# A change to a kernel

A Trainium2 kernel in raw Bass. Each change is traced through the code before it is run; then its result is given, and at the end why.

## The inputs

From the reference program:

~~~python
D_MODEL = 1024
BATCH = 1
SEQ = 512
DEPTH = 1
N_MIXERS = 4
MIX_WIDTH = 256
HEAD_DIM = 64
N_HEADS = 4
NORM_EPS = 1e-6
NEG_INF = -1e30
GDN_CONV = 4
GDN_CHUNK = 64
SG_CHUNK = 128
SG_GROUPS = 4
SG_GROUP_DIM = MIX_WIDTH // SG_GROUPS
RWKV_DECAY_RANK = 64
RWKV_A_RANK = 64
RWKV_GN_EPS = 64e-5
RW_WIDTH = 3 * MIX_WIDTH + RWKV_DECAY_RANK + RWKV_A_RANK
NSA_KV_DIM = HEAD_DIM
NSA_CMP_LEN = 32
NSA_CMP_STRIDE = 16
NSA_CMP_RATIO = NSA_CMP_LEN // NSA_CMP_STRIDE
NSA_CMP_HIDDEN = 64
NSA_SEL_BLOCK = 64
NSA_N_SEL = 8
NSA_FORCE_BONUS = 1e4
NSA_WINDOW = 256
NSA_Q_BLOCK = 128
NSA_SEL_Q_BLOCK = 64
IN_SPLITS = (
    3 * MIX_WIDTH,
    N_HEADS,
    N_HEADS,
    MIX_WIDTH,
    MIX_WIDTH,
    MIX_WIDTH,
    MIX_WIDTH,
    RW_WIDTH,
    MIX_WIDTH,
    MIX_WIDTH,
    6 * NSA_KV_DIM,
    3 * N_HEADS,
    MIX_WIDTH,
    N_MIXERS * D_MODEL,
)
IN_OFFSETS = tuple(sum(IN_SPLITS[: i + 1]) for i in range(len(IN_SPLITS) - 1))
D_IN = sum(IN_SPLITS)
DEPTH_2 = 2
def setup_inputs(seed=0):
    out = dict(first_inputs(seed))
    for name, value in second_inputs(seed + 1).items():
        if name != "x":
            out[name + "_2"] = value
    return out
def setup_inputs(seed=0):
    import zlib
    import numpy as np
    out = dict(_drawn_inputs(seed))
    spreads = {}
    factors = {'sg_ln_gain': 4.47,
     'sg_ln_bias': 8.0,
     'sg_b_s': 3.12,
     'rw_w_up': 5.35,
     'rw_a0': 5.534,
     'rw_k_k': 4.156,
     'rw_k_a': 4.079,
     'rw_gn_bias': 8.0,
     'nsa_cmp_pos': 6.628,
     'norm_mix_g_2': 8.0,
     'norm_mlp_g_2': 2.785,
     'qk_gain_a_2': 8.0,
     'lambda_a_2': 6.512,
     'subln_g_a_2': 8.0,
     'qk_gain_b_2': 8.0,
     'gate_bias_2': 8.0}
    for name, (base, spread) in spreads.items():
        noise = np.random.default_rng([zlib.crc32(name.encode()), seed]).standard_normal(out[name].shape)
        drawn = base * np.exp(spread * noise) if base else spread * noise
        out[name] = jnp.asarray(drawn.astype(out[name].dtype))
    for name, factor in factors.items():
        out[name] = (out[name] * factor).astype(out[name].dtype)
    return out
~~~

## The kernel

This version passes the check below. Parts that the changes do not touch are left out, as marked.

~~~python
# ... lines 1 to 3 stand in the diff
import concourse.mybir as mybir
from concourse.alu_op_type import AluOpType as ALU
ACT = mybir.ActivationFunctionType
F32 = mybir.dt.float32
F32R = mybir.dt.float32r
I32 = mybir.dt.int32
AX_X = mybir.AxisListType.X
P = 128
T = 512
D = 1024
NT = T // P
ND = D // P
H = 4
E = 64
MIX = 256
EPS = 1e-6
NEG = -1e30
QKV0, A0, B0, Z0, U0, V0, SZ0 = 0, 768, 772, 776, 1032, 1288, 1544
RW0, RWZ0, NQ0, NKV0, NG0, NZ0, MERGE0 = 1800, 2696, 2952, 3208, 3592, 3604, 3860
TM_VS, TM_VW, TM_NG, TM_NZ, NS_W = 0, 64, 128, 140, 396
RING = 3
SLOT = 4096
STOP = None
LN_AND_EXP = "natural_log_exp_and_others"
class Signal:
# ... lines 29 to 33 left out
    def one(self):
        self.count += 1
        return self.sem, 1
    def dma(self):
        self.count += 16
        return self.sem, 16
    def at(self, k):
        assert k > 0
        return self.sem, self.base + k
# ... lines 43 to 50 left out
    def all_of_stage(self, k):
        return self.sem, self.base + k
    def all(self):
        return self.sem, self.count
class Stop(Exception):
    pass
def columns(w, lo, n, k0=0, nk=None):
    v = w.rearrange("(k p) c -> p k c", p=P)
    return v[:, k0:(v.shape[1] if nk is None else k0 + nk), lo:lo + n]
# ... lines 60 to 67 stand in the diff
            own = [(columns(a["w_branch"][0, 2 * half + i], c * P, P), (2 * ND + 2 * i) * P) for i in range(2)]
            plan.append((("merge", c, half), gates + own))
    for c in range(2):
        plan.append((("out", c), [(columns(a["w_out"][0], c * 512, 512), 0)]))
    for l in range(2):
# ... lines 73 to 86 left out
        for c in range(2):
            plan.append((("out", l, c), [(columns(a["w_out_2"][l], c * 512, 512), 0)]))
        for r in range(4):
            for c in range(2):
                plan.append((("up", l, 2 * r + c), [(columns(a["w_mlp_up_2"][l], (2 * r + c) * 512, 512), 0)]))
# ... lines 92 to 99 stand in the diff
        self.ring = nc.alloc_sbuf_tensor("weight_ring", [P, RING, SLOT], F32)
        self.lo = nc.alloc_sbuf_tensor_at("weight_ring_lo", [P, RING, SLOT], F32R, offset=at)
        self.hi = None
        self.landed = [Signal(nc, f"weights_landed_{s}") for s in range(RING)]
        self.released = []
        self.plan = weight_plan(arrays)
# ... lines 106 to 114 stand in the diff
        self.next_hi = self.next_lo = 0
        self.need = []
        count = [0] * RING
        for n, (_, parts) in enumerate(self.plan):
            count[n % RING] += 16 * len(parts)
            self.need.append(count[n % RING])
    def take(self, pe, key, width):
        n = self.number[key]
        pe.wait_ge(self.landed[n % RING].sem, self.need[n])
        s = self.ring[:, n % RING, :]
        return s[:, 0:SLOT // width * width].rearrange("p (k c) -> p k c", c=width)
    def piece(self, q):
        m, j = q // PIECES_OF_CHUNK, q % PIECES_OF_CHUNK
        n, width = self.in_parts[m], self.widths[m]
# ... lines 129 to 132 left out
    def split_hi(self, act):
        n, m, (w, hi, _) = self.piece(self.next_hi)
        if self.next_hi % PIECES_OF_CHUNK == 0:
            act.wait_ge(self.landed[n % RING].sem, self.need[n])
# ... lines 137 to 139 left out
        act.activation(hi, w, ACT.Copy).then_inc(self.hi_done, 1)
        self.next_hi += 1
    def split_lo(self, dve):
        n, m, (w, hi, lo) = self.piece(self.next_lo)
        dve.wait_ge(self.hi_done, self.next_lo + 1)
        dve.tensor_tensor(lo, w, hi.bitcast(F32), ALU.subtract).then_inc(self.lo_done, 1)
        self.next_lo += 1
    def pieces_until(self, key, ahead):
        n = self.number[key]
        m = self.in_parts.index(n)
        more = m + 1 < len(self.in_parts) and self.in_parts[m + 1] == n + 1
        return PIECES_OF_CHUNK * (m + 1) + (ahead if more else 0)
    def parts(self, key):
        n = self.number[key]
        m = self.in_parts.index(n)
        width = self.widths[m]
        view = lambda s: s[:, 0:ND * width].rearrange("p (k c) -> p k c", c=width)
        return view(self.hi[self.hi_slot[m]][:]), view(self.lo[:, n % RING, :])
    def wait_parts(self, pe, key, k):
        m = self.in_parts.index(self.number[key])
        if k % (ND // PIECES_OF_CHUNK) == 0:
            pe.wait_ge(self.lo_done, PIECES_OF_CHUNK * m + k * PIECES_OF_CHUNK // ND + 1)
    def release(self, signal):
        self.released.append((signal, signal.count))
    def feed(self, sp):
        limit = len(self.plan) if self.limit is None else self.limit
        while self.loaded < min(limit, len(self.released) + RING):
# ... lines 167 to 172 left out
            for view, offset, *among in self.plan[n][1]:
                _, k, c = view.shape
                if among:
                    dst = self.ring[:, n % RING, 0:k * among[0]].rearrange("p (k c) -> p k c", c=among[0])
                    dst = dst[:, :, offset:offset + c]
                else:
                    dst = self.ring[:, n % RING, offset:offset + k * c].rearrange("p (k c) -> p k c", c=c)
# ... lines 180 to 182 left out
ARENA = 31488
# ... lines 184 to 192 left out
PAR_SPLIT = PAR["c_2"]
# ... lines 194 to 196 left out
        self.scores = Signal(nc, "scores_done")
# ... lines 198 to 204 left out
class Normalisation:
    def __init__(self, kernel, gain, shift, rs, dst, by_class=False):
        self.gain, self.shift, self.rs, self.dst, self.xT, self.by_class = gain, shift, rs, dst, kernel.xT, by_class
        self.scaled, self.shifted = kernel.scaled, kernel.shifted
    def vector(self, dve):
        from_ = (lambda v: v.rearrange("p (m c) -> p c m", c=NT)) if self.by_class else (lambda v: v)
        to = (lambda v: v.rearrange("p (c m) -> p c m", c=NT)) if self.by_class else (lambda v: v)
        for k in range(ND):
            dve.scalar_tensor_tensor(to(self.dst[:, k, :]), from_(self.xT[:, k, :]), self.gain(k), from_(self.rs),
                                     ALU.mult, ALU.mult).then_inc(*self.scaled.one())
    def scalar(self, act):
        if self.shift is not None:
            for k in range(ND):
                act.wait_ge(*self.scaled.at(k + 1))
                act.activation(self.dst[:, k, :], self.dst[:, k, :], ACT.Identity, bias=self.shift(k))\
                   .then_inc(*self.shifted.one())
    def ready(self, k):
# ... lines 222 to 229 stand in the diff
        self.nc, self.a, self.out = nc, arrays, out
        Signal.everyone = []
        self.w = Weights(nc, arrays)
        self.bank = [nc.alloc_psum_tensor(f"bank{b}", [P, 512], F32) for b in range(8)]
# ... lines 234 to 236 left out
        self.hT = sb("hT", [P, ND, T])
        self.ident = sb("ident", [P, P])
        self.ones = sb("ones", [P, P])
        self.par = sb("par", [P, PAR_N])
        at = (nc.sbuf_base + 31) // 32 * 32
        self.arena = sb("arena", [P, ARENA])
        def part(name, shape, offset):
            return nc.alloc_sbuf_tensor_at(name, [P] + shape, F32R, offset=offset)
        self.split_h = [part("h_hi", [ND, T], at + 4 * H_HI_AT), part("h_lo", [ND, T], h_at)]
        self.split_u = [part(f"hidden_{p}", [ND, T], at + 4 * (SPLIT_AT + j * ND * T)) for j, p in
                        enumerate(("hi", "lo"))]
# ... lines 248 to 253 stand in the diff
        self.mm_done = Signal(nc, "mm_done")
        self.evac_act = Signal(nc, "evac_act")
        self.evac_dve = Signal(nc, "evac_dve")
        self.act_order = Signal(nc, "act_order")
        self.dve_order = Signal(nc, "dve_order")
        self.pool_order = Signal(nc, "pool_order")
        self.act_ready = Signal(nc, "act_ready")
        self.dve_ready = Signal(nc, "dve_ready")
        self.pool_ready = Signal(nc, "pool_ready")
        self.stored = Signal(nc, "stored")
        self.moved = Signal(nc, "near_values_moved")
        self.scaled = Signal(nc, "norm_scaled")
        self.shifted = Signal(nc, "norm_shifted")
# ... lines 267 to 274 left out
    def sb(self, name, shape, dt=F32):
# ... lines 276 to 286 left out
    def end_stage(self, name):
# ... lines 288 to 292 left out
                def _(sp):
                    for s in self.w.landed:
                        sp.wait_ge(*s.all())
            raise Stop
    def order(self, eng, signal):
        def seq(ins):
            ins.then_inc(*signal.one())
            eng.wait_ge(*signal.all())
        return seq
    def load(self):
# ... lines 303 to 306 left out
        with nc.Block() as block:
            @block.gpsimd
            def _(pool):
                seq = self.order(pool, self.pool_order)
                pool.memset(self.ones[:], 1.0).then_inc(*self.pool_order.one())
                seq(pool.memset(self.ident[:], 0.0))
                pool.affine_select(out=self.ident[:], in_=self.ident[:], compare_op=ALU.not_equal, fill=1.0,
                                   base=0, pattern=[[-1, P]], channel_multiplier=1).then_inc(*self.pool_ready.one())
# ... lines 315 to 331 left out
            def _(dve):
                for k in range(ND):
                    dve.wait_ge(*self.mm_done.at(k + 1))
                    dve.tensor_copy(self.xT[:, k, :], self.bank[k][:]).then_inc(*self.evac_dve.one())
                dve.wait_ge(*self.mm_done.at(ND + 1))
                dve.tensor_copy(self.par[:], self.bank[0][:, 0:PAR_N]).then_inc(*self.evac_dve.one())
            @block.scalar
            def _(act):
                for name, n in PAR_ROWS:
                    c0 = PAR[name]
                    half, r = (0, c0) if c0 < PAR_SPLIT else (1, c0 - PAR_SPLIT)
# ... lines 343 to 345 left out
                    act.dma_start(rows[r:r + n, half, :], v.rearrange("(r q) -> r q", q=P))\
                       .then_inc(*self.params_landed.dma())
            @block.sync
            def _(sp):
                sp.dma_start(x_tm, a["x"][0].rearrange("(i p) d -> p i d", p=P)).then_inc(*self.x_landed.dma())
                self.w.feed(sp)
        self.top = keep
        self.end_stage("load")
    def rms(self, name, gain, shift=None, by_class=False):
# ... lines 355 to 358 left out
        self.norm = Normalisation(self, gain, shift, rs, self.hT, by_class)
        with nc.Block() as block:
            @block.scalar
            def _(act):
                act.preload_act_table_set(LN_AND_EXP)
                for k in range(ND):
                    if k >= 2:
                        act.wait_ge(*self.mm_done.at(k - 1))
                    act.activation(sq[:, k % 2, :], self.xT[:, k, :], ACT.Square).then_inc(*self.act_ready.one())
# ... lines 368 to 370 left out
                act.activation(rs, rs, ACT.Exp, scale=-0.5).then_inc(*self.act_ready.one())
            @block.tensor
            def _(pe):
                for k in range(ND):
                    pe.wait_ge(*self.act_ready.at(k + 1))
                    pe.matmul(self.bank[0][:], self.ones[:], sq[:, k % 2, :], start=k == 0,
                              stop=k == ND - 1).then_inc(*self.mm_done.one())
            @block.vector
            def _(dve):
                dve.wait_ge(*self.mm_done.at(ND))
                dve.tensor_scalar(rs, self.bank[0][:], 1.0 / D, EPS, ALU.mult, ALU.add)\
                   .then_inc(*self.dve_ready.one())
                if by_class:
                    dve.wait_ge(*self.act_ready.at(ND + 1))
                    self.norm.vector(dve)
            @block.sync
            def _(sp):
# ... lines 388 to 442 stand in the diff
        self.z_gdn = self.take(NT, MIX)
        self.z_rw = self.take(NT, MIX)
        self.qkvT = self.take(6, T + 3)
        self.rwT = self.take(7, T + 1)
# ... lines 447 to 506 stand in the diff
        N = len(units)
        self.row_sum, self.row_max = self.take(N * parts), self.take(N * parts)
        row_max = self.row_max
        NROW = 3 * parts
# ... lines 511 to 524 left out
        with nc.Block() as block:
            @block.tensor
            def _(pe):
                def scores(n, u):
                    for j, part in enumerate(u["parts"]):
# ... lines 530 to 540 left out
                        ins.then_inc(*sig.scores.one())
                def turn(n, u):
                    if u.get("mix"):
                        pe.wait_ge(*sig.mixed.at(mixes[n]))
                    else:
                        pe.wait_ge(*sig.exps.at(n * parts + 1))
# ... lines 547 to 553 left out
                def sums(n, u):
# ... lines 555 to 558 left out
                    lo, hi = u["cols"]
# ... lines 560 to 566 left out
            def _(dve):
# ... lines 568 to 580 left out
                            ins = dve.tensor_tensor_reduce(row(q, m), s, part["table"], 0.125, -3e38,
                                                           ALU.add, ALU.max, row_max[:, q:q + 1])
# ... lines 583 to 585 left out
                def mix(n, u):
                    if u.get("mix"):
                        q = n * parts
                        dve.wait_ge(*sig.exps.at(q + parts))
# ... lines 590 to 598 left out
            def _(act):
                def exps(n, u):
                    act.wait_ge(*sig.maxima.at(n + 1))
                    for j, part in enumerate(u["parts"]):
                        q, m = n * parts + j, part["n"]
                        if q >= NROW:
                            act.wait_ge(*sig.turned.at((q - NROW) // parts + 1))
# ... lines 606 to 608 left out
                def copy(n, u):
# ... lines 610 to 617 left out
            def _(sp):
                self.w.feed(sp)
        self.top = keep
        self.end_stage(name)
    def sparse_attention(self):
        nc, a = self.nc, self.a
        NC = T // 16 - 1
        keep = self.top
        self.y_nsa = self.take(NT, MIX)
# ... lines 627 to 647 stand in the diff
                    act.wait_ge(*self.mm_done.at(j + 2))
                    act.activation(hidden[0:E, j, :], self.bank[1 + j][0:E, 0:NC], ACT.Gelu_apprx_tanh)\
# ... lines 650 to 683 stand in the diff
            def _(sp):
                self.w.feed(sp)
        self.top = o
        self.end_stage("nsa_compress")
        SLOPES = [2.0 ** (-8.0 * (h + 1) / H) for h in range(H)]
# ... lines 689 to 691 left out
        cmp = self.take(NT, H, NC)
        seen = self.take(NT, NC)
        gsum = self.take(H)
        with nc.Block() as block:
            @block.gpsimd
            def _(pool):
                pool.iota(dist, [[-1, T]], base=3 * P, channel_multiplier=1, allow_small_or_imprecise_dtypes=True)\
                    .then_inc(*self.pool_ready.one())
                pool.iota(seen, [[P, NT], [-16, NC]], base=-31, channel_multiplier=1,
                          allow_small_or_imprecise_dtypes=True).then_inc(*self.pool_ready.one())
                seq = seqs(pool, self.pool_order)
                pool.wait_ge(*self.dve_ready.at(1))
                pool.affine_select(out=sel, in_=sel, compare_op=ALU.is_ge, fill=NEG, base=3 * P,
                                   pattern=[[0, H], [-1, T]], channel_multiplier=1).then_inc(*self.pool_order.one())
# ... lines 706 to 714 left out
            def _(dve):
                dve.wait_ge(*self.pool_ready.at(2))
                for h in range(H):
# ... lines 718 to 721 left out
                    dve.tensor_scalar(cmp[:, :, h, :], seen, s, None, ALU.mult).then_inc(*self.dve_order.one())
                dve.wait_ge(*self.dve_order.all())
                dve.tensor_scalar(seen, seen, 0.0, None, ALU.is_ge).then_inc(*self.dve_ready.one())
            @block.sync
            def _(sp):
                self.w.feed(sp)
        self.end_stage("nsa_tables")
        units, groups = [], []
# ... lines 730 to 748 stand in the diff
                        units[-1]["mix"] = lambda dve, seq, q, rows, i=i: dve.tensor_tensor(
                            rows[0], rows[0], seen[:, i, :], ALU.mult)
                    q += 1
                def take_out(dve, seq, bank, i=i, kind=kind, g=g):
# ... lines 753 to 758 left out
                    by = gsum.unsqueeze(2).broadcast_to([P, H, E])
                    if kind == 0:
                        return dve.tensor_tensor(y, sums, by, ALU.mult)
                    part = self.scratch[:, 0:MIX].rearrange("p (h e) -> p h e", h=H)
# ... lines 763 to 771 left out
        self.top = keep + NT * MIX
# ... lines 773 to 806 left out
            def _(pool):
                pool.wait_ge(*self.params_landed.all_of_stage(48))
                pool.affine_select(out=w_rows, in_=w_rows, compare_op=ALU.is_ge, fill=0.0, base=0,
                                   pattern=[[0, H], [-1, P]], channel_multiplier=1)\
                    .then_inc(*self.pool_ready.one())
# ... lines 812 to 862 left out
            def _(sp):
                self.w.feed(sp)
        self.top = keep
        self.end_stage("sg")
    def mixer_preparation(self):
        nc, a = self.nc, self.a
        CH = 64
        self.top = self.after_mixer_inputs
# ... lines 871 to 886 left out
        qkvT, rwT = self.qkvT, self.rwT
        landed = self.params_landed
# ... lines 889 to 996 left out
            def _(sp):
                self.w.feed(sp)
        self.top = keep
        self.end_stage("prep")
    def recurrence(self, kind, take, bank, square):
        a = self.a
        gdn = kind == "gdn"
        CH = 64
# ... lines 1005 to 1010 left out
        first = 3 if gdn else 1
# ... lines 1012 to 1020 left out
        S, Sd = take(MIX), take(MIX)
# ... lines 1022 to 1043 left out
        landed = self.params_landed
# ... lines 1045 to 1266 left out
        def vector(dve):
# ... lines 1268 to 1276 left out
            for i in range(NT):
# ... lines 1278 to 1374 left out
                for c in range(2):
                    ps = slice(c * CH, (c + 1) * CH)
# ... lines 1377 to 1379 left out
                    by = dec[0:E, :].rearrange("e (h c) -> e h c", c=2)[:, :, c].unsqueeze(2)\
# ... lines 1381 to 1408 left out
    def recurrences(self):
# ... lines 1410 to 1412 left out
        blocks = [self.hT[:, j, :] for j in range(ND)] + [ring[:, 512 * j:512 * j + 512] for j in range(20)]
        squares = [ring[:, 10240 + 1024 * j:10240 + 1024 * (j + 1)].rearrange("p (i c) -> p i c", c=MIX)
                   for j in range(2)]
        def take(*dims):
            if dims == (H, P) and blocks:
                return blocks.pop().rearrange("p (h t) -> p h t", h=H)
            return self.take(*dims)
# ... lines 1420 to 1423 left out
            while running:
                running = [g for g in running if next(g, "end") != "end"]
        with nc.Block() as block:
            @block.tensor
            def _(pe):
# ... lines 1429 to 1434 stand in the diff
                side_by_side(2, dve)
        self.top = keep
        self.end_stage("rwkv")
    def split_products(self, name, tiles, inputs, norm=None):
        nc = self.nc
        NB = 8
# ... lines 1441 to 1443 left out
        for t, tile in enumerate(tiles):
            K = tile.get("K", 0)
# ... lines 1446 to 1448 left out
        chunks = {}
# ... lines 1450 to 1461 left out
        last = [n + 1 == len(pieces) or pieces[n + 1][0] > t for n, (t, _, _) in enumerate(pieces)]
        done_with = [n + 1 for n in range(len(pieces)) if last[n]]
        def emptied(t):
            which = tiles[t]["by"]
            return (self.evac_act if which == "act" else self.evac_dve).at(sum(x["by"] == which
                                                                               for x in tiles[:t + 1]))
        def empty(eng, seq, which, done, t):
            tile = tiles[t]
            if tile["by"] == which:
                eng.wait_ge(*pe_done.at(done_with[t]))
                for other in tile.get("needs", ()):
                    eng.wait_ge(*emptied(other))
                tile["empty"](eng, seq, self.bank[t % NB][:]).then_inc(*done.one())
# ... lines 1475 to 1483 left out
                        for key, width in tiles[t].get("takes", ()) if k0 == 0 else ():
# ... lines 1485 to 1526 left out
                    for _ in range(tile.get("frees", 0) if last[n] else 0):
                        self.w.release(pe_done)
            @block.sync
            def _(sp):
                self.w.feed(sp)
        self.end_stage(name)
    def by_k(self, src, parts, n=ND):
        return [(src[:, k, :], parts[0][:, k, :], parts[1][:, k, :]) for k in range(n)]
    def gated_sum(self, name, mixT, plan, inputs, norm=None):
        tiles = []
# ... lines 1537 to 1539 left out
        for c in range(ND):
            for j, (chunk, frees, gate_weights, branch, bias) in enumerate(plan(c)):
                buf = len(readers) % 2
                g, b = len(tiles), len(tiles) + 1
                tiles.append(dict(
                    by="act", weights=gate_weights, K=ND, x=self.split_h, needs=readers[-2:-1],
                    takes=[(chunk, P)] if chunk else [],
                    empty=lambda e, seq, ps, buf=buf, bias=bias: e.activation(
# ... lines 1548 to 1553 left out
                tiles.append(dict(by="dve", needs=[g] + ([b - 2] if j else []), empty=add,
                                  frees=int(frees), **branch))
# ... lines 1556 to 1558 left out
    def merge(self):
# ... lines 1560 to 1562 left out
        def plan(c):
            branches = []
            for i in range(4):
                key, j = ("merge", c, i // 2), i % 2
                branches.append((key if j == 0 else None, j == 1,
                                 lambda ch, key=key, j=j: ch[key][:, j * ND:(j + 1) * ND, :],
                                 dict(weights=lambda ch, key=key, j=j: ch[key][:, 2 * ND + 2 * j:2 * ND + 2 * j + 2, :],
                                      K=2, x=[part[:, 2 * i:2 * i + 2, :] for part in y]), 0.0))
# ... lines 1571 to 1577 left out
        tiles = []
# ... lines 1579 to 1588 left out
                tiles[-1]["takes"] = [(k_, 512)]
            if c % 4 == 3:
                tiles[-1]["frees"] = 1
# ... lines 1592 to 1610 left out
        place, above = self.take(1), self.take(3)
        dist_i = self.nc_dist
        landed = self.params_landed
# ... lines 1614 to 1700 left out
            def _(sp):
                self.w.feed(sp)
        self.top = keep
# ... lines 1704 to 1714 left out
            def _(act):
                if l == 0:
                    for k in range(ND):
                        act.activation(self.xT[:, k, :], self.hT[:, k, :], ACT.Copy).then_inc(*self.evac_act.one())
# ... lines 1719 to 1721 left out
                def copy(c):
                    dve.wait_ge(*self.mm_done.at(c + 1))
                    if c >= 2:
                        dve.wait_ge(*self.pe_ready.at(c - 1))
                    dve.tensor_copy(row[0:1, c % 2, :], self.bank[c % 2][0:1, :]).then_inc(*self.evac_dve.one())
# ... lines 1727 to 1768 left out
            def _(sp):
                self.w.feed(sp)
        self.top = keep
        self.end_stage(f"mod{l}")
    def queries_keys(self, name, chunks, norm=None):
        width = 512
        nc = self.nc
        keep = self.top
        G, NC_ = width // E, width // P
# ... lines 1778 to 1785 left out
        squared, summed, rooted, normed, emptied = (self.act_ready, self.dve_ready, self.act_order, self.evac_dve,
                                                    self.evac_act)
        h, h_first, h_split = self.split_h, self.shifted, self.pool_ready
# ... lines 1789 to 1893 left out
            def _(sp):
                self.w.feed(sp)
        self.top = keep
        self.end_stage(name)
    def values(self, name, chunks, moves=None):
        nc = self.nc
        NB = 8
        units = [(c, i) for c in range(len(chunks)) for i in range(NT)]
        h = self.split_h
        by_act = [i % 2 for _, i in units]
        def emptied(n):
            which = by_act[n]
            return (self.evac_act if which else self.evac_dve).at(sum(x == which for x in by_act[:n + 1]))
# ... lines 1907 to 2038 left out
            def _(sp):
                self.w.feed(sp)
        self.top = keep
# ... lines 2042 to 2138 left out
            def _(sp):
                self.w.feed(sp)
        self.top = keep
# ... lines 2142 to 2160 left out
        self.top = keep
        self.rms(f"rms_mlp{l}", lambda k: self.gain_f[:, k:k + 1], mod(3))
        self.mlp(l, mod(5))
        self.top = keep
# ... lines 2165 to 2170 left out
        tiles = [(r, way, c) for r in range(4) for way in ("up", "down") for c in range(ND)]
        N = len(tiles)
        NB = 8
# ... lines 2174 to 2251 left out
            def _(sp):
                self.w.feed(sp)
# ... lines 2254 to 2259 left out
            def _(pe):
                for n in range(8):
                    i, half = n // 2, n % 2
                    for k in range(4):
                        ins = pe.transpose(self.bank[n][:, k * P:(k + 1) * P],
                                           self.xT[:, 4 * half + k, i * P:(i + 1) * P], self.ident[:])
                    ins.then_inc(*self.mm_done.one())
            @block.vector
            def _(dve):
                for n in range(8):
                    dve.wait_ge(*self.mm_done.at(n + 1))
                    dve.tensor_copy(y[:, n // 2, n % 2 * 512:n % 2 * 512 + 512], self.bank[n][:])\
                       .then_inc(*self.evac_dve.one())
            @block.sync
            def _(sp):
                for i in range(NT):
                    sp.wait_ge(*self.evac_dve.at(2 * i + 2))
                    sp.dma_start(self.out[0].rearrange("(m c) d -> c m d", c=NT)[i], y[:, i, :]).then_inc(*self.stored.dma())
                sp.wait_ge(*self.stored.all())
# ... lines 2279 to 2290 left out
        self.top = self.after_ys
        self.merge()
        self.top = 0
# ... lines 2294 to 2324 left out
~~~

## The check

Each version is built for the chip and then run in the instruction-level simulator with its race detector on. The run must end, and the outputs must be finite and agree with the reference within bounds. A version can fail by a data race, a semaphore race, a deadlock, NaN or inf, wrong values, a read of memory that it has not written, or a refusal by the build. The simulator fills memory that was never written with NaN and refuses most reads of bytes that still belong to an earlier tile.

## Change 1, to the kernel above

~~~diff
--- before.py
+++ after.py
@@ -1,3 +1,4 @@
+import itertools
 import math
 import numpy as np
 import concourse.bass as bass
@@ -60,8 +61,11 @@
 def weight_plan(a):
     plan = []
     w = a["w_in"][0]
-    for lo, hi in P1_CHUNKS:
-        plan.append((("p1", lo), [(columns(w, lo, hi - lo), 0)]))
+    for name, ranges in P1_CHUNKS.items():
+        width, parts = p1_width(name), []
+        for lo, hi in ranges:
+            parts.append((columns(w, lo, hi - lo), sum(v.shape[-1] for v, *_ in parts), width))
+        plan.append((("p1", name), parts))
     for c in range(ND):
         for half in range(2):
             gates = [(columns(w, MERGE0 + (2 * half + i) * D + c * P, P), i * ND * P) for i in range(2)]
@@ -92,8 +96,12 @@
             for c in range(2):
                 plan.append((("down", l, r, c), [(columns(a["w_mlp_down_2"][l], c * 512, 512, r * ND, ND), 0)]))
     return plan
-P1_CHUNKS = [(0, 384), (384, 768), (768, 1032), (1032, 1544), (1544, 1800), (1800, 2312), (2312, 2696),
-             (2696, 2952), (2952, 3464), (3464, 3860)]
+KS0, VS0, KW0 = NKV0 + 2 * E, NKV0 + 3 * E, NKV0 + 4 * E
+P1_CHUNKS = {"qkv": [(QKV0, QKV0 + 512)], "qkv_nq": [(QKV0 + 512, A0), (NQ0, NKV0)], "rw": [(RW0, RW0 + 512)],
+             "rw_cmp": [(RW0 + 512, RWZ0), (NKV0, KS0)], "uv": [(U0, SZ0)], "zz": [(SZ0, RW0), (RWZ0, NQ0)],
+             "ab": [(A0, U0), (VS0, KW0)], "keys": [(KS0, VS0), (KW0, MERGE0)]}
+def p1_width(name):
+    return sum(hi - lo for lo, hi in P1_CHUNKS[name])
 class Weights:
     def __init__(self, nc, arrays):
         at = (nc.sbuf_base + 31) // 32 * 32
@@ -106,9 +114,13 @@
         self.loaded = 0
         self.limit = len(P1_CHUNKS)
         self.number = {key: n for n, (key, _) in enumerate(self.plan)}
-        self.in_parts = [n for n, (key, _) in enumerate(self.plan) if key[0] in ("a", "b")]
-        self.widths = [256 if self.plan[n][0][::2] == ("b", 3) else 512 for n in self.in_parts]
-        self.hi_slot = [m % (len(self.in_parts) // 2) % 2 for m in range(len(self.in_parts))]
+        self.in_parts = [n for n, (key, _) in enumerate(self.plan) if key[0] in ("p1", "a", "b")]
+        def width(key):
+            return p1_width(key[1]) if key[0] == "p1" else 256 if key[::2] == ("b", 3) else 512
+        self.widths = [width(self.plan[n][0]) for n in self.in_parts]
+        n1 = len(P1_CHUNKS)
+        per_layer = (len(self.in_parts) - n1) // 2
+        self.hi_slot = [2 + m % 2 if m < n1 else (m - n1) % per_layer % 2 for m in range(len(self.in_parts))]
         self.before = [max([j for j in range(m) if self.hi_slot[j] == self.hi_slot[m]], default=None)
                        for m in range(len(self.in_parts))]
         self.hi_done, self.lo_done = nc.alloc_semaphore("chunk_hi_done"), nc.alloc_semaphore("chunk_lo_done")
@@ -222,8 +234,12 @@
         return (self.scaled if self.shift is None else self.shifted).at(k + 1)
     def first_part(self, act, hi, k):
         act.wait_ge(*self.scaled.at(k + 1))
+        if self.shift is None:
+            return act.activation(hi, self.dst[:, k, :], ACT.Copy)
         return act.activation(hi, self.dst[:, k, :], ACT.Identity, bias=self.shift(k))
     def second_part(self, dve, hi, lo, k):
+        if self.shift is None:
+            return dve.tensor_tensor(lo, self.dst[:, k, :], hi.bitcast(F32), ALU.subtract)
         return dve.scalar_tensor_tensor(lo, self.dst[:, k, :], self.shift(k), hi.bitcast(F32), ALU.add, ALU.subtract)
 class Kernel:
     def __init__(self, nc, arrays, out):
@@ -248,6 +264,8 @@
         self.split_w = [part(f"weights_{p}", [2, ND, P], at + 4 * (SPLIT_AT + 2 * ND * T + j * 2 * ND * P))
                         for j, p in enumerate(("hi", "lo"))]
         self.w.hi = [part(f"chunk_hi_{j}", [SLOT], at + 4 * (CHUNKS_AT + (1 - j) * SLOT)) for j in range(2)]
+        self.first_hi = part("first_h_hi", [ND, T], at)
+        self.w.hi += [part(f"first_chunk_hi_{j}", [SLOT], at + 4 * (ARENA - (2 - j) * SLOT)) for j in range(2)]
         self.top = 0
         self.params_landed = Signal(nc, "params_landed")
         self.x_landed = Signal(nc, "x_landed")
@@ -388,55 +406,8 @@
                 self.w.feed(sp)
         self.top = keep
         self.end_stage(name)
-    def products(self, name, tiles, norm=None):
+    def first_projection(self):
         nc = self.nc
-        NB = 8
-        def emptied(t):
-            which = tiles[t]["by"]
-            return which, sum(x["by"] == which for x in tiles[:t + 1])
-        with nc.Block() as block:
-            @block.tensor
-            def _(pe):
-                chunks = {}
-                for t, tile in enumerate(tiles):
-                    for key, width in tile.get("takes", ()):
-                        chunks[key] = self.w.take(pe, key, width)
-                    if t >= NB:
-                        which, n = emptied(t - NB)
-                        pe.wait_ge(*(self.evac_act if which == "act" else self.evac_dve).at(n))
-                    pairs = tile["pairs"](chunks)
-                    m = tile["shape"]
-                    for j, (lhsT, rhs) in enumerate(pairs):
-                        if norm is not None and t == 0:
-                            pe.wait_ge(*norm.ready(j))
-                        ins = pe.matmul(self.bank[t % NB][0:m[0], 0:m[1]], lhsT, rhs, start=j == 0,
-                                        stop=j == len(pairs) - 1)
-                    ins.then_inc(*self.mm_done.one())
-                    for _ in range(tile.get("frees", 0)):
-                        self.w.release(self.mm_done)
-            def empty(eng, which, done, order):
-                if norm is not None:
-                    (norm.scalar if which == "act" else norm.vector)(eng)
-                seq = self.order(eng, order)
-                for t, tile in enumerate(tiles):
-                    if tile["by"] == which:
-                        eng.wait_ge(*self.mm_done.at(t + 1))
-                        for other in tile.get("needs", ()):
-                            by, n = emptied(other)
-                            eng.wait_ge(*(self.evac_act if by == "act" else self.evac_dve).at(n))
-                        m = tile["shape"]
-                        tile["empty"](eng, seq, self.bank[t % NB][0:m[0], 0:m[1]]).then_inc(*done.one())
-            @block.scalar
-            def _(act):
-                empty(act, "act", self.evac_act, self.act_order)
-            @block.vector
-            def _(dve):
-                empty(dve, "dve", self.evac_dve, self.dve_order)
-            @block.sync
-            def _(sp):
-                self.w.feed(sp)
-        self.end_stage(name)
-    def first_projection(self):
         self.ysT = self.take(8, T)
         self.after_ys = self.top
         self.ab = self.take(NT, 8)
@@ -447,60 +418,113 @@
         self.after_mixer_inputs = self.top
         self.sg = self.take(NT, 3 * MIX)
         self.ns = self.take(NT, NS_W)
-        self.nsa_qT = self.take(H, T)
-        self.nsa_kvT = self.take(4, T)
-        hT = self.hT
+        self.nsa_qT = self.take(2, T)
+        self.nsa_kT = self.take(2, T)
+        self.nsa_cmpT = self.take(T)
+        assert self.top <= ARENA - 2 * SLOT
+        NB = 8
+        h, h_first, h_split, norm = (self.first_hi, self.split_h[1]), self.shifted, self.pool_ready, self.norm
+        features = {"qkv": [self.qkvT[:, c, 3:] for c in range(4)],
+                    "qkv_nq": [self.qkvT[:, 4 + c, 3:] for c in range(2)] + [self.nsa_qT[:, f, :] for f in range(2)],
+                    "rw": [self.rwT[:, c, 1:] for c in range(4)],
+                    "rw_cmp": [self.rwT[:, 4 + c, 1:] for c in range(3)] + [self.nsa_cmpT],
+                    "keys": [self.nsa_kT[:, 0, :]]}
         tiles = []
-        def fm(key, width, lo, m, dst, **more):
-            tiles.append(dict(by="dve", shape=(m, T), pairs=lambda ch: [
-                (ch[key][:, k, lo:lo + m], hT[:, k, :]) for k in range(ND)],
-                empty=lambda e, seq, ps: e.tensor_copy(dst, ps), **more))
-        def tmaj(key, lo, n, i, empty, by="act", **more):
-            tiles.append(dict(by=by, shape=(P, n), pairs=lambda ch: [
-                (hT[:, k, i * P:(i + 1) * P], ch[key][:, k, lo:lo + n]) for k in range(ND)], empty=empty, **more))
-        def func(f, dst):
-            return lambda e, seq, ps: e.activation(dst, ps, f)
-        def copy(dst):
-            return lambda e, seq, ps: e.tensor_copy(dst, ps)
-        for lo, hi in P1_CHUNKS:
-            key, width = ("p1", lo), hi - lo
-            first = len(tiles)
-            if lo < A0:
-                for c in range(lo // P, hi // P):
-                    fm(key, width, c * P - lo, P, self.qkvT[:, c, 3:])
-            elif lo == A0:
-                for i in range(NT):
-                    tmaj(key, 0, 8, i, copy(self.ab[:, i, :]), by="dve")
-                    tmaj(key, 8, MIX, i, func(ACT.Silu, self.z_gdn[:, i, :]))
-            elif lo == U0:
-                for i in range(NT):
-                    tmaj(key, 0, 512, i, func(ACT.Gelu_apprx_tanh, self.sg[:, i, 0:512]))
-            elif lo == SZ0:
-                for i in range(NT):
-                    tmaj(key, 0, MIX, i, func(ACT.Silu, self.sg[:, i, 512:768]))
-            elif lo in (RW0, RW0 + 512):
-                for c in range((lo - RW0) // P, (hi - RW0) // P):
-                    fm(key, width, RW0 + c * P - lo, P, self.rwT[:, c, 1:])
-            elif lo == RWZ0:
-                for i in range(NT):
-                    tmaj(key, 0, MIX, i, func(ACT.Silu, self.z_rw[:, i, :]))
-            elif lo == NQ0:
-                for h in range(H):
-                    fm(key, width, h * E, E, self.nsa_qT[0:E, h, :])
-                for j in range(3):
-                    fm(key, width, MIX + j * E, E, self.nsa_kvT[0:E, j, :])
-                for i in range(NT):
-                    tmaj(key, MIX + 3 * E, E, i, copy(self.ns[:, i, TM_VS:TM_VS + E]), by="dve")
-            else:
-                fm(key, width, 0, E, self.nsa_kvT[0:E, 3, :])
-                for i in range(NT):
-                    tmaj(key, E, E, i, copy(self.ns[:, i, TM_VW:TM_VW + E]), by="dve")
-                    tmaj(key, 2 * E, 12, i, func(ACT.Sigmoid, self.ns[:, i, TM_NG:TM_NG + 12]))
-                for i in range(NT):
-                    tmaj(key, 2 * E + 12, MIX, i, func(ACT.Silu, self.ns[:, i, TM_NZ:TM_NZ + MIX]))
-            tiles[first]["takes"] = [(key, width)]
-            tiles[-1]["frees"] = 1
-        self.products("p1", tiles, self.norm)
+        for name in P1_CHUNKS:
+            of_features = len(features.get(name, ()))
+            tiles += [(name, "features", c, c * P, P) for c in range(of_features)]
+            if p1_width(name) > of_features * P:
+                lo = of_features * P
+                tiles += [(name, "tokens", i, lo, p1_width(name) - lo) for i in range(NT)]
+        by_dve = list(itertools.accumulate(kind == "features" or name in ("ab", "keys") for name, kind, *_ in tiles))
+        by_act = list(itertools.accumulate(kind == "tokens" for _, kind, *_ in tiles))
+        last = [t + 1 == len(tiles) or tiles[t + 1][0] != tiles[t][0] for t in range(len(tiles))]
+        place = [sum(x[0] == tile[0] for x in tiles[:t]) for t, tile in enumerate(tiles)]
+        with nc.Block() as block:
+            @block.tensor
+            def _(pe):
+                for t, (name, kind, i, lo, n) in enumerate(tiles):
+                    key = ("p1", name)
+                    w = self.w.parts(key)
+                    if t >= NB:
+                        if by_dve[t - NB]:
+                            pe.wait_ge(*self.evac_dve.at(by_dve[t - NB]))
+                        if by_act[t - NB]:
+                            pe.wait_ge(*self.evac_act.at(by_act[t - NB]))
+                    out = self.bank[t % NB]
+                    for k in range(ND):
+                        if t == 0:
+                            pe.wait_ge(*h_split.at(k + 1))
+                        if place[t] == 0:
+                            self.w.wait_parts(pe, key, k)
+                        for a_, b_ in ((0, 0), (1, 0), (0, 1)):
+                            x, y = h[a_][:, k, :], w[b_][:, k, lo:lo + n]
+                            if kind == "features":
+                                ins = pe.matmul(out[:], y, x, start=k + a_ + b_ == 0, stop=k == ND - 1 and b_ == 1)
+                            else:
+                                ins = pe.matmul(out[:, 0:n], x[:, i * P:(i + 1) * P], y, start=k + a_ + b_ == 0,
+                                                stop=k == ND - 1 and b_ == 1)
+                    ins.then_inc(*self.mm_done.one())
+                    if last[t]:
+                        self.w.release(self.mm_done)
+            @block.scalar
+            def _(act):
+                while self.w.next_hi < self.w.pieces_until(("p1", "qkv"), 0):
+                    self.w.split_hi(act)
+                for k in range(ND):
+                    norm.first_part(act, h[0][:, k, :], k).then_inc(*h_first.one())
+                for t, (name, kind, i, lo, n) in enumerate(tiles):
+                    if self.w.next_hi < self.w.pieces_until(("p1", name), place[t] + 1):
+                        self.w.split_hi(act)
+                    if kind == "features":
+                        continue
+                    act.wait_ge(*self.mm_done.at(t + 1))
+                    out = self.bank[t % NB]
+                    if name == "uv":
+                        act.activation(self.sg[:, i, 0:512], out[:], ACT.Gelu_apprx_tanh).then_inc(*self.evac_act.one())
+                    elif name == "zz":
+                        act.activation(self.sg[:, i, 512:], out[:, 0:MIX], ACT.Silu).then_inc(*self.act_order.one())
+                        act.activation(self.z_rw[:, i, :], out[:, MIX:], ACT.Silu).then_inc(*self.evac_act.one())
+                    elif name == "ab":
+                        act.activation(self.z_gdn[:, i, :], out[:, 8:8 + MIX], ACT.Silu).then_inc(*self.evac_act.one())
+                    else:
+                        act.activation(self.ns[:, i, TM_NZ:TM_NZ + MIX], out[:, E + 12:n], ACT.Silu)\
+                           .then_inc(*self.evac_act.one())
+                for t, (name, kind, i, lo, n) in enumerate(tiles):
+                    if name == "keys" and kind == "tokens":
+                        act.activation(self.ns[:, i, TM_NG:TM_NG + 12], self.bank[t % NB][:, E:E + 12], ACT.Sigmoid)\
+                           .then_inc(*self.act_order.one())
+            @block.vector
+            def _(dve):
+                norm.vector(dve)
+                while self.w.next_lo < self.w.pieces_until(("p1", "qkv"), 0):
+                    self.w.split_lo(dve)
+                for k in range(ND):
+                    dve.wait_ge(*h_first.at(k + 1))
+                    norm.second_part(dve, h[0][:, k, :], h[1][:, k, :], k).then_inc(*h_split.one())
+                for t, (name, kind, i, lo, n) in enumerate(tiles):
+                    if self.w.next_lo < self.w.pieces_until(("p1", name), place[t] + 1):
+                        self.w.split_lo(dve)
+                    out = self.bank[t % NB]
+                    if kind == "features":
+                        dve.wait_ge(*self.mm_done.at(t + 1))
+                        dve.tensor_copy(features[name][i], out[:]).then_inc(*self.evac_dve.one())
+                    elif name == "ab":
+                        dve.wait_ge(*self.mm_done.at(t + 1))
+                        dve.tensor_copy(self.ab[:, i, :], out[:, 0:8]).then_inc(*self.dve_order.one())
+                        dve.tensor_copy(self.ns[:, i, TM_VS:TM_VS + E], out[:, 8 + MIX:n]).then_inc(*self.evac_dve.one())
+                    elif name == "keys":
+                        dve.wait_ge(*self.mm_done.at(t + 1))
+                        dve.tensor_copy(self.ns[:, i, TM_VW:TM_VW + E], out[:, 0:E]).then_inc(*self.evac_dve.one())
+            @block.sync
+            def _(sp):
+                self.w.feed(sp)
+                keys = [t for t, tile in enumerate(tiles) if tile[:2] == ("keys", "features")][0]
+                sp.wait_ge(*self.evac_dve.at(by_dve[keys]))
+                sp.dma_start(self.nsa_kT[0:E, 1, :], self.nsa_kT[E:P, 0, :]).then_inc(*self.moved.dma())
+                sp.dma_start(self.nsa_kT[E:P, 1, :], self.nsa_kT[0:E, 0, :]).then_inc(*self.moved.dma())
+                sp.wait_ge(*self.moved.all())
+        self.end_stage("p1")
     def attention(self, name, units, groups, parts=1):
         nc = self.nc
         keep = self.top
@@ -627,21 +651,21 @@
         kcT = self.take(NC)
         vc = self.take(E)
         o = self.top
-        w1 = self.take(2, 32, E)
+        w1 = self.take(32, E)
         w2 = self.take(2, E)
-        pos_rows = self.take(E)
+        pos_rows = self.take(2, E)
         posT = self.take(2, 32)
-        blocks = self.take(2, 32, NC)
+        blocks = self.take(32, NC)
         hidden = self.take(2, NC)
-        kvT = self.nsa_kvT
+        half = lambda j: slice(j * E, (j + 1) * E)
         landed, seqs = self.params_landed, self.order
         with nc.Block() as block:
             @block.scalar
             def _(act):
-                act.dma_start(pos_rows[0:E, :], a["nsa_cmp_pos"][0].rearrange("j p e -> (j p) e"))\
-                   .then_inc(*landed.dma())
                 for j in range(2):
-                    act.dma_start(w1[0:E, j], a["nsa_cmp_w1"][0, j].rearrange("(p e) h -> e p h", e=E))\
+                    act.dma_start(pos_rows[0:E, j, :], a["nsa_cmp_pos"][0].rearrange("j p e -> (j p) e"))\
+                       .then_inc(*landed.dma())
+                    act.dma_start(w1[half(j)], a["nsa_cmp_w1"][0, j].rearrange("(p e) h -> e p h", e=E))\
                        .then_inc(*landed.dma())
                     act.dma_start(w2[0:E, j], a["nsa_cmp_w2"][0, j]).then_inc(*landed.dma())
                 for j in range(2):
@@ -650,34 +674,36 @@
                        .then_inc(*self.act_ready.one())
             @block.tensor
             def _(pe):
-                pe.wait_ge(*landed.all_of_stage(16 * 5))
-                pe.transpose(self.bank[0][0:E, 0:E], pos_rows[0:E, :], self.ident[0:E, 0:E])\
+                pe.wait_ge(*landed.all_of_stage(16 * 6))
+                pe.transpose(self.bank[0][:, 0:E], pos_rows[0:E].rearrange("p j e -> p (j e)"), self.ident[0:E, 0:E])\
                   .then_inc(*self.mm_done.one())
+                pe.wait_ge(*self.dve_ready.at(4))
+                for p in range(32):
+                    for j in range(2):
+                        ins = pe.matmul(self.bank[1 + j][0:E, 0:NC], w1[half(j), p, :], blocks[half(j), p, :],
+                                        start=p == 0, stop=p == 31)
+                        if p == 31:
+                            ins.then_inc(*self.mm_done.one())
+                pe.wait_ge(*self.act_ready.at(2))
                 for j in range(2):
-                    pe.wait_ge(*self.dve_ready.at(2 * j + 2))
-                    for p in range(32):
-                        ins = pe.matmul(self.bank[1 + j][0:E, 0:NC], w1[0:E, j, p, :], blocks[0:E, j, p, :],
-                                        start=p == 0, stop=p == 31)
-                    ins.then_inc(*self.mm_done.one())
-                pe.wait_ge(*self.act_ready.at(2))
-                pe.matmul(self.bank[3][0:E, 0:NC], w2[0:E, 0, :], hidden[0:E, 0, :], start=True, stop=True)\
-                  .then_inc(*self.mm_done.one())
+                    ins = pe.matmul(self.bank[3][half(j), 0:NC], w2[0:E, 0, :], hidden[0:E, 0, :], start=True, stop=True)
+                ins.then_inc(*self.mm_done.one())
                 pe.matmul(self.bank[4][0:NC, 0:E], hidden[0:E, 1, :], w2[0:E, 1, :], start=True, stop=True)\
                   .then_inc(*self.mm_done.one())
             @block.vector
             def _(dve):
                 seq = seqs(dve, self.dve_order)
                 dve.wait_ge(*self.mm_done.at(1))
-                seq(dve.tensor_copy(posT[0:E], self.bank[0][0:E, 0:E].rearrange("p (j q) -> p j q", j=2)))
+                seq(dve.tensor_copy(posT, self.bank[0][:, 0:E].rearrange("p (j q) -> p j q", j=2)))
                 for j in range(2):
-                    x = kvT[0:E, j, :].rearrange("e (n p) -> e p n", p=16)
-                    for half in range(2):
-                        ps = slice(16 * half, 16 * half + 16)
-                        dve.tensor_tensor(blocks[0:E, j, ps, :], x[:, :, half:half + NC],
-                                          posT[0:E, j, ps].unsqueeze(2).broadcast_to([E, 16, NC]), ALU.add)\
+                    x = self.nsa_cmpT[half(j)].rearrange("e (n p) -> e p n", p=16)
+                    for end in range(2):
+                        ps = slice(16 * end, 16 * end + 16)
+                        dve.tensor_tensor(blocks[half(j), ps, :], x[:, :, end:end + NC],
+                                          posT[half(j), j, ps].unsqueeze(2).broadcast_to([E, 16, NC]), ALU.add)\
                            .then_inc(*self.dve_ready.one())
                 dve.wait_ge(*self.mm_done.at(4))
-                dve.tensor_copy(kcT[0:E, :], self.bank[3][0:E, 0:NC]).then_inc(*self.dve_order.one())
+                dve.tensor_copy(kcT, self.bank[3][:, 0:NC]).then_inc(*self.dve_order.one())
                 dve.wait_ge(*self.mm_done.at(5))
                 dve.tensor_copy(vc[0:NC, :], self.bank[4][0:NC, 0:E]).then_inc(*self.dve_order.one())
             @block.sync
@@ -730,19 +756,20 @@
         part_of = {}
         q = 0
         for i in range(NT):
-            qs = [self.nsa_qT[0:E, h, i * P:(i + 1) * P] for h in range(H)]
+            qs = [self.nsa_qT[half(h % 2), h // 2, i * P:(i + 1) * P] for h in range(H)]
             kinds = [(0, 0, None), (1, 0, TM_VS), (2, max(0, i - 2), TM_VW)]
             for kind, b0, vcol in kinds:
                 g = len(groups)
                 part_of[g] = q
                 for h in range(H):
                     if kind == 0:
-                        part = dict(scores=[(qs[h], kcT[0:E, :])], n=NC, table=cmp[:, i, h, :])
+                        part = dict(scores=[(qs[h], kcT[half(h % 2), :])], n=NC, table=cmp[:, i, h, :])
                         values = [vc[0:NC, :]]
                     else:
                         nk = (i + 1 - b0) * P
                         table = sel[:, h, T - nk:] if kind == 1 else win[:, h, 3 * P - nk:]
-                        part = dict(scores=[(qs[h], kvT[0:E, 1 + kind, b0 * P:(i + 1) * P])], n=nk, table=table)
+                        keys = self.nsa_kT[half(h % 2), (h + kind - 1) % 2, b0 * P:(i + 1) * P]
+                        part = dict(scores=[(qs[h], keys)], n=nk, table=table)
                         values = [self.ns[:, b, vcol:vcol + E] for b in range(b0, i + 1)]
                     units.append(dict(parts=[part], values=values, cols=(h * E, (h + 1) * E), group=g))
                     if kind == 0:
@@ -1429,6 +1456,7 @@
                 side_by_side(0, pe)
             @block.scalar
             def _(act):
+                act.preload_act_table_set(LN_AND_EXP)
                 side_by_side(1, act)
             @block.vector
             def _(dve):
~~~

### Trace

1. Hunks in order.
- An `itertools` import; `weight_plan` loads each p1 chunk from several column ranges into one ring slot at offsets, with a third element `width`.
- `P1_CHUNKS` becomes a dict of 8 chunks.
- `Weights`: p1 joins `in_parts`, `widths` and `hi_slot` (slots 2 and 3).
- `Normalisation`: `first_part` and `second_part` get a branch for `shift is None`.
- `Kernel`: new aliases `first_hi` at byte `at` and two `first_chunk_hi` at the arena's end.
- `products` goes; `first_projection` is rewritten over 8 banks with `scaled`, `shifted`, `pool_ready`, `evac_*` and `moved`.
- `nsa_compress` is packed on 128 partitions; the attention operands are re-indexed; one table preload is added in the rwkv block.

2. Do the columns match? NKV0=3208 gives KS0=3336, VS0=3400, KW0=3464. Widths are qkv 512, qkv_nq 256+256, rw 512, rw_cmp 384+128, uv 512, zz 256+256, ab 264+64=328, keys 64+396=460. The keys chunk holds ks, kw, vw, ng, nz: 128 feature columns, then 332 token columns, split 0:64, 64:76 and 76:332. The copies use `0:E`, `E:E + 12` and `E + 12:n`. For ab they use 0:8, 8:264 and 264:328. All match.

3. Does the ring count agree? `self.need` adds `16 * len(parts)`, so a two-range chunk waits for 32 more. The `among` branch places a range at `offset` within rows of `width`; keys needs 8*460=3680 words, within 4096. Part of `feed` and of `piece` is left out; the printed lines agree.

4. Tiles: seven chunks of 4, then keys with 1+4, so 33. Tile 8 waits `by_dve[0]`=1 (`by_act[0]`=0 is skipped). Tile 24 (ab, bank 0) follows tile 16 (uv): `by_dve[16]`=16 and `by_act[16]`=1. Tile 32 (keys, bank 0) follows tile 24 (ab): `by_dve[24]`=17, `by_act[24]`=9. The matching increments exist: one `evac_act` per token tile, one `evac_dve` per feature, ab or keys tile. The late Sigmoids read banks 5, 6, 7 and 0, which nothing rewrites in this block. The earlier of two reads in ab and zz posts only an order signal, but it precedes the posting read on the same strict-FIFO engine. No cycle shows in these waits.

5. Do two engines read one bank together? For ab, ACT runs `act.wait_ge(*self.mm_done.at(t + 1))` then reads `out[:, 8:8 + MIX]`, while DVE waits for the same value and reads `out[:, 0:8]` and `out[:, 8 + MIX:n]`. Tile 24 has both in bank 0, all quadrants, with no wait between them. The keys tokens do the same. The removed code gave a and b, vw, ng and the gates separate tiles, hence separate banks. The Trainium skill's PSUM page says ScalarE-read with VectorE-read in one bank and quadrant raises `PSUM_COLLISION`, even at disjoint columns. Whether the race detector counts a pair of reads is not shown, so this stands as a live B suspicion.

6. Arena space. The takes are 4096 (ysT), 32, 1024, 1024, 6*515=3090, 7*513=3591, 3072, 1584, 1024, 1024, 512; the sum is 20073. The assert's bound is 31488-8192=23296, so it holds if the top starts at 0. The chunk parts lie at 23296 and 27392, clear of the takes.

7. `first_hi` covers arena words 0 to 4095, the bytes of `ysT`. No p1 instruction writes `ysT`. Does something else still live there? `norm.vector(dve)` reads `from_(self.rs)` for all eight k within this block. `rs` is made in `rms`, whose allocation lines are left out, but it ends with `self.top = keep`, the pattern of temporaries from `take`. Printed lines set `self.top = 0` at the start, and `load` restores its entry value. With `sq` of 2*512 words and `rs` of 512 taken from 0, both lie in words 0 to 1535, inside `first_hi`. The old p1 was safe with that placement, because its first write was `ab` at word 4096.

8. Run it. DVE's k=0 product posts `scaled` 1; ACT passes `act.wait_ge(*self.scaled.at(k + 1))` and writes `hi` words 0 to 511. At k=2 ACT needs only `scaled` 3 and writes words 1024 to 1535. DVE's products k=3 to 7 still read `rs`, and no line makes ACT wait for `scaled` 8 before that write. Under this placement any position of `rs` among the first three blocks is overwritten while later products may read it. The preceding weight splits on ACT only delay that write. The exact slot of `rs` is unseen, so the overlap is inferred from `keep` and the top, not certain.

9. Is the split otherwise sound? `second_part` waits `h_first`, which follows `scaled`; `lo = dst - hi` is elementwise, in place if `h_at` is hT's address. PE waits `pool_ready` k+1, posted by DVE after both parts. The operands are F32R, like the other split products.

10. nsa_compress: 2*3 DMAs give 96, matching `16 * 6`. The transpose of [64,128] gives [128,64]; its rows 64 to 127 hold the second copy, so `posT[half(j), j, ps]` has the right partitions. `mm_done` counts transpose 1, hidden products 2 and 3, kcT 4, vc 5; the waits are `j + 2`, 4 and 5. The two kcT matmuls start at output partitions 0 and 64, so their `start=True` clears cover different quadrants. The row tiles at partitions 0 and 64 write different banks, 1 and 2.

11. Attention keys: slot 0 holds ks above kw, and the two DMAs fill slot 1 swapped after `evac_dve.at(by_dve[keys])`. For h=1, kind=1: slot 1, half 1, ks. For h=0, kind=2: slot 1, half 0, kw. `qs` uses the same half. The block waits `moved.all()`. This closes correctly.

12. Ranking: the `rs` overlap is met first, at the start of p1, and needs no unusual schedule for a detector to see an unordered write and read. The shared-bank reads at tile 24 come second and point to the same class. Against this stands the unseen allocation of `rs`; were it elsewhere, the read pairs alone might be tolerated. The forecast is a data race in p1.

Verdict before the run: it fails with a data race (chance of passing: 36 in 100).

### Result

The version failed with a data race.

~~~text
PsumBankConflict: PSUM bank conflict (core 0): Activation READ(bank0) and the earlier DVE READ(bank0) both use PSUM bank 0, partitions 0-31, and nothing orders them: the earlier instruction is DVE instruction #73 and engine Activation is only synchronized with DVE instructions through #70.
Prior Instruction I-1319 : DVE TensorCopy out=[dt.float32@arena_set+15929:[[31488, 128], [1, 64]]] in=[dt.float32@bank0_set+264:[[512, 128], [1, 64]]]  update:S[evac_dve]++1
Current Instruction I-1179 : ACT Activation wait:S[mm_done]>=42 out=[dt.float32@arena_set+4128:[[31488, 128], [1, 256]]] in=[dt.float32@bank0_set+8:[[512, 128], [1, 256]], 0, 1, 0] func=ActivationFunctionType.Silu  update:S[evac_act]++1
~~~

## Trying a fix

Step 5 found this: at tile 24 DVE instruction #73 reads `bank0` columns from 264 and ACT, released by `mm_done` 42, reads from 8. The `keys` token tiles repeat it. ACT needs DVE's `evac_dve` count for the same tile, which also covers the late Sigmoids.

~~~diff
--- before.py
+++ after.py
@@ -480,4 +480,6 @@
                         continue
                     act.wait_ge(*self.mm_done.at(t + 1))
+                    if name in ("ab", "keys"):
+                        act.wait_ge(*self.evac_dve.at(by_dve[t]))
                     out = self.bank[t % NB]
                     if name == "uv":
~~~

For `ab` and `keys` tokens, `by_dve[t]` counts the tile's own last DVE copy, so ACT reads each shared bank after DVE has left it. No cycle follows: DVE needs only `mm_done` and high pieces that ACT issues before this wait. The `rs` overlap of step 8 was not reported before tile 24, which weakens it. Later packed stages have not yet run and remain the main risk. Chance of passing: 80 in 100.

The patched version passed the check.

The run confirms the added wait and shows no second fault in the later packed stages under this check; the patched version was not run on a chip. It cures the fault. ACT's and DVE's reads of one "ab" or "keys" token tile no longer overlap, and the change's shared tiles stay. The mirrored wait, DVE on `evac_act`, would serve "ab", but the late Sigmoids of "keys" would need an order of their own.

## Why change 1 failed

The deciding rule comes from the message and from the Trainium skill's PSUM page: two engines may not access one bank and quadrant at once, reads included. The removed `products` path gave these columns separate tiles, each read by one engine; where two such tiles fell in one bank, the tensor engine's wait on the earlier evacuation before it wrote the bank again ordered the two reads.

A chip would be harmed: that page measured ScalarE-read against VectorE-read raising `PSUM_COLLISION` with mostly wrong data when the streams overlap. This kernel on a chip: not run.

The trace in hindsight. The forecast's class was right, but step 12 put a wrong cause first: "the `rs` overlap is met first". The patched version adds only the wait and passes, so the simulator finds no race on `rs`; steps 7 and 8 rested on left-out allocation lines. Step 5 had the true cause, and its doubt whether "a pair of reads" counts is settled: it does.

Step 7 is false in "its first write was `ab` at word 4096": the first old tile wrote `qkvT`; `ab` is only the lowest address. Step 5 is false in "hence separate banks": the old tiles 45 (vw) and 53 (gates), both for `i` = 0, each used bank 5, and the tensor engine's wait for the evacuation of tile `t - NB` kept their reads apart. Step 6's "if the top starts at 0" is confirmed: 4096+32 = 4128 and 12857+3072 = 15929 match the message.

To carry over. When a change merges products that ScalarE and VectorE each evacuate into one PSUM tile, check for a semaphore between the two reads; a shared wait on the matmul orders neither, and disjoint columns of the bank do not help.
